# A change to a kernel

A Trainium2 kernel in Tile. Each change is traced through the code before it is run; then its result is given, and at the end why.

## The inputs

From the reference program:

~~~python
D_MODEL = 1024
BATCH = 1
SEQ = 128
DEPTH = 2
DEC_BATCH = 1
DEC_SEQ = 512
PAST_LEN = 128
GRID_W = 64
Q_BLOCK = 128
HEAD_DIM = 64
GA_HEADS = 8
GA_KV_HEADS = 2
NA_HEADS = 8
NA_WIN_ROWS = 8
NA_WIN_COLS = 16
SSM_WIDTH = 512
SSM_GROUP_CH = 16
SSM_GROUPS = SSM_WIDTH // SSM_GROUP_CH
SSM_STATE = 64
D_FF = 2816
N_BRANCH = 3
ROPE_THETA = 10000.0
EPS = 1e-6
STEP_MIN = 1e-3
STEP_MAX = 1e-1
GA_Q_W = GA_HEADS * HEAD_DIM
GA_KV_W = GA_KV_HEADS * HEAD_DIM
NA_W = NA_HEADS * HEAD_DIM
IN_SPLITS = (GA_Q_W, GA_KV_W, GA_KV_W, SSM_WIDTH, NA_W, NA_W, NA_W, N_BRANCH * D_MODEL)
IN_WIDTH = GA_Q_W + 2 * GA_KV_W + SSM_WIDTH + 3 * NA_W + N_BRANCH * D_MODEL
kernel_name = 'hybrid_flow_trunk_step'
~~~

The reference program's inputs, by name, type and shape:

~~~text
x_prompt: float32 [1, 128, 1024]
x_sample: float32 [1, 512, 1024]
c: float32 [1, 1024]
cache_ga_k: float32 [1, 2, 128, 2, 64]
cache_ga_v: float32 [1, 2, 128, 2, 64]
cache_na_k: float32 [1, 2, 128, 8, 64]
cache_na_v: float32 [1, 2, 128, 8, 64]
state_ssm_re: float32 [1, 2, 2, 32, 64]
state_ssm_im: float32 [1, 2, 2, 32, 64]
c_ctx: float32 [1024]
w_mod: float32 [2, 1024, 6144]
b_mod: float32 [2, 6144]
norm_g: float32 [2, 4, 1024]
w_in: float32 [2, 1024, 5888]
qk_norm_g: float32 [2, 2, 64]
na_rpb: float32 [2, 8, 15, 31]
ssm_lam_re: float32 [2, 2, 32, 64]
ssm_lam_im: float32 [2, 2, 32, 64]
ssm_log_step: float32 [2, 2, 32]
ssm_b_re: float32 [2, 2, 32, 64, 16]
ssm_b_im: float32 [2, 2, 32, 64, 16]
ssm_c_re: float32 [2, 2, 32, 16, 64]
ssm_c_im: float32 [2, 2, 32, 16, 64]
ssm_d: float32 [2, 512]
w_glu: float32 [2, 512, 512]
w_br_a: float32 [2, 512, 1024]
w_br_b: float32 [2, 512, 1024]
w_br_c: float32 [2, 512, 1024]
w_out: float32 [2, 1024, 1024]
w_up: float32 [2, 1024, 5632]
conv_w: float32 [2, 3, 5632]
conv_b: float32 [2, 5632]
w_down: float32 [2, 2816, 1024]
~~~

## The kernel

This version passes the check below. Parts that the changes do not touch are left out, as marked.

~~~python
from contextlib import ExitStack
import numpy as np
import concourse.bass as bass
import concourse.tile as tile
from concourse import mybir
from concourse.masks import make_identity
F = mybir.dt.float32
R = mybir.dt.float32r
I32 = mybir.dt.int32
ALU = mybir.AluOpType
AF = mybir.ActivationFunctionType
AX = mybir.AxisListType
NL = 2
D = 1024
NT = 640
HA = 384
EPS = 1e-6
NFF = 22
CP = 643
MAGIC = 12582912.0
INV_2PI = 0.15915494309189535
PI_C1 = 6.28125
PI_C2 = 0.0019350051879882812
PI_C3 = 3.019916050561733e-07
HALF_PI = 1.5707963267948966
PI_MAX = 3.1415925
RSQ_C = float(2.0 ** -64.5 / 2.0886)
HALVES = ((0, HA), (HA, NT - HA))
B_LRE, B_LIM, B_LST, B_H0, B_SD, B_CW, B_CB, B_BM, B_NG, NBLOB = (
    0, 64, 128, 192, 256, 260, 392, 436, 484, 516)
AHEAD = (14, 12)
EARLY = (4, 2)
HALF_U = (0, 4)
HALF_UP = 5
KEEP = {8: 7, NFF: 3}
GROUPS = {8: ((0, 1), (2,), (3, 4)), NFF: ((0, 1, 2), (3, 4))}
ORDER = {8: (range(8), range(1, 8), (1, 2, 7, 6, 5, 4, 3, 0)), NFF: (range(NFF), range(NFF - 1, -1, -1))}
NCH = NL * (134 + sum(k - n for k, n in KEEP.items()))
class Trunk:
    def __init__(self, tc, A, O):
        self.tc, self.nc, self.A, self.O = tc, tc.nc, A, O
        self.held, self.place = {}, {}
        self.keys, self.kept = [], {}
    def top(self):
        return self.tc.high_priority()
    def run_all(self, gen):
        for _ in gen:
            pass
    def weave(self, gen, bg, rate):
        due = 0.0
        for _ in gen:
            due += rate
            while due >= 1.0:
                next(bg, None)
                due -= 1.0
            yield
        yield from bg
    def ps(self):
        self.n_ps += 1
        if self.n_ps % 3 == 0 and not self.apart:
            return self.m1()
        return self.p_mm.tile([128, 512], F, tag="mm", name="mm", bufs=2)
    def m1(self):
        return self.p_m1.tile([128, 512], F, tag="m1", name="m1")
    def tq(self):
        return self.p_tq.tile([128, 512], F, tag="tq", name="tq")
    def px(self):
        return self.p_mx.tile([128, 512], F, tag="mx", name="mx")
    def tp(self, name="tp"):
        return self.p_tp.tile([128, 512], F, tag="tp", name=name)
    def tt(self, out, a, b, op):
        return self.nc.vector.tensor_tensor(out=out, in0=a, in1=b, op=op)
    def mul(self, out, a, b):
        self.tt(out, a, b, ALU.mult)
    def add(self, out, a, b):
        self.tt(out, a, b, ALU.add)
    def sub(self, out, a, b):
        return self.tt(out, a, b, ALU.subtract)
    def ts(self, out, a, s1, op0, s2=None, op1=None):
        if op1 is None:
            self.nc.vector.tensor_scalar(out=out, in0=a, scalar1=s1, scalar2=None, op0=op0)
        else:
            self.nc.vector.tensor_scalar(out=out, in0=a, scalar1=s1, scalar2=s2, op0=op0, op1=op1)
    def stt(self, out, a, s, b, op0, op1):
        self.nc.vector.scalar_tensor_tensor(out=out, in0=a, scalar=s, in1=b, op0=op0, op1=op1)
    def cpy(self, out, a):
        self.nc.vector.tensor_copy(out=out, in_=a)
    def act(self, out, a, func=AF.Copy, scale=None, bias=None, accum=None):
        kw = {}
        if scale is not None:
            kw["scale"] = scale
        if bias is not None:
            kw["bias"] = bias
        if accum is not None:
            kw["accum_out"] = accum
        return self.nc.scalar.activation(out=out, in_=a, func=func, **kw)
    def memset(self, out, value):
        self.nc.vector.memset(out, value)
    def dma(self, out, in_):
        return self.nc.sync.dma_start(out=out, in_=in_)
    def st(self, shape, tag):
        return self.p_st.tile(shape, F, tag=tag, name=tag)
    def split(self, hi, lo, src, scale=None):
        if scale is None:
            return self.act(hi, src), self.sub(lo, src, hi.bitcast(F))
        else:
            self.act(hi, src, scale=scale)
            self.stt(lo, src, scale, hi.bitcast(F), ALU.mult, ALU.subtract)
    def rsqrt(self, ss, n, count, tag):
        ms, y, t = (self.st([128, n], f"rs{x}{tag}") for x in "myt")
        self.ts(ms, ss, 1.0 / count, ALU.mult, EPS, ALU.add)
        self.nc.vector.tensor_scalar(
            out=t.bitcast(I32), in0=ms.bitcast(I32), scalar1=1, scalar2=0x7FFFFFFF,
            op0=ALU.logical_shift_right, op1=ALU.bitwise_xor)
        self.ts(y, t, RSQ_C, ALU.mult)
        for _ in range(3):
            self.stt(t, y, -0.5, y, ALU.mult, ALU.mult)
            self.mul(t, t, ms)
            self.stt(y, t, 1.5, y, ALU.add, ALU.mult)
        return y
    def ws_init(self):
        self.third = None
        self.n_load = self.n_prep = self.n_use = 0
        self.raw_t, self.hl_t = {}, {}
    def ws_load(self, upto):
        while self.n_load < min(upto, NCH):
            if self.n_load in self.hl_t:
                self.n_load += 1
                continue
            pool = self.p_raw
            if self.third is not None and self.n_load % 3 == 2:
                pool = self.third
            t = pool.tile([128, 1024], F, tag="raw", name="raw")
            self.last_ws = self.dma(t, self.A["wst"][self.n_load])
            self.raw_t[self.n_load] = t
            self.n_load += 1
    def ws_prep(self, upto):
        while self.n_prep < min(upto, NCH):
            i = self.n_prep
            self.ws_load(i + 1)
            if i not in self.hl_t:
                if i in self.place:
                    hi, lo = self.place.pop(i)
                else:
                    hi = self.p_hi.tile([128, 1024], R, tag="hi", name="hi")
                    lo = self.p_lo.tile([128, 1024], R, tag="lo", name="lo")
# ... lines 147 to 153 left out
    def ws_early(self, first, n, pool):
        for i in range(first, first + n):
            raw = self.p_raw.tile([128, 1024], F, tag="raw", name="raw")
            self.dma(raw, self.A["wst"][i])
            self.hl_t[i] = [pool.tile([128, 1024], R, tag=f"{x}{i % 2}", name=f"e{x}") for x in ("hi", "lo")]
            self.split(*self.hl_t[i], raw)
    def ws_next(self, *key):
        i = self.n_use
        self.keys.append(key)
        with self.top():
            self.ws_prep(i + 3)
            self.ws_load(i + 5)
        self.n_use += 1
        return self.hl_t.pop(i)
    def w_view(self, K, *key):
        return [t.rearrange("p (k c) -> p k c", k=K) for t in self.ws_next(*key)]
    def w_pair(self, *key):
        t2 = [t.rearrange("p (j k c) -> p j k c", j=2, k=4) for t in self.ws_next(*key)]
        return [[t[:, j] for t in t2] for j in range(2)]
    def mm(self, out, lhsT, rhs, start, stop):
        return self.nc.tensor.matmul(out=out, lhsT=lhsT, rhs=rhs, start=start, stop=stop)
    def transpose(self, out, in_):
        return self.nc.tensor.transpose(out, in_, self.ident)
    def fm_half(self, out, w, a, K, c, n):
        wh, wl = w
        for k in range(K):
            ah, al = (x[:, c:c + n] for x in a(k))
            self.mm(out, wh[:, k, :], ah, k == 0, False)
            self.mm(out, wh[:, k, :], al, False, False)
            self.last_mm = self.mm(out, wl[:, k, :], ah, False, k == K - 1)
    def fm_quarters(self, items):
        banks = (self.ps(), self.ps(), self.ps(), self.tq())
        W = [self.w_view(8, *key) for key, _ in items]
# ... lines 187 to 199 left out
    def fm_run(self, items, skew=0):
        order = [(i, hf) for hf in range(2) for i in range(skew)]
        order += [(i, hf) for i in range(skew, len(items)) for hf in range(2)]
        W, hs = {}, self.h
        for i, hf in order:
            key, evac = items[i]
            if i not in W:
# ... lines 207 to 215 left out
    def tm_run(self, name, l, kper, n, evac):
        outs = [self.px() if t < 2 else self.ps() for t in range(5)]
        for k0 in range(0, 8, kper):
            hi, lo = self.w_view(kper, name, l, k0 // kper)
            for j in range(kper):
                k = k0 + j
                for t, o in enumerate(outs):
                    a = slice(t * 128, t * 128 + 128)
                    self.mm(o[:, :n], self.h[0][:, k, a], hi[:, j, :], k == 0, False)
                    self.mm(o[:, :n], self.h[0][:, k, a], lo[:, j, :], False, False)
# ... lines 226 to 230 left out
    def run(self):
        with ExitStack() as es:
# ... lines 233 to 240 left out
            self.p_lo = self.pool(es, "lo", 3)
            self.p_h = self.pool(es, "h")
            self.p_s = self.pool(es, "slots")
            self.extra()
            self.setup()
            for l in range(NL):
                self.mixer(l)
                self.mix_out(l)
                self.ffn(l)
            self.es_skew.close()
            self.es_x.close()
    def extra(self):
        es = self.es_x = ExitStack()
        self.p_mx = self.pool(es, "mx", 2, space=bass.MemoryType.PSUM)
        self.p_tq = self.pool(es, "tq", space=bass.MemoryType.PSUM)
        self.p_m1 = self.pool(es, "m1", space=bass.MemoryType.PSUM)
        self.apart = False
    def pool(self, es, name, bufs=1, **kw):
        return es.enter_context(self.tc.tile_pool(name=name, bufs=bufs, **kw))
    def scratch(self):
        return self.p_d.tile([128, 1024], F, tag="scratch", name="scratch")
    def slot_m(self, dt=F):
        return self.p_s.tile([128, 8, NT], dt, tag="m", name="m")
    def slot_a(self, shape, dt=F):
        return self.p_s.tile(shape, dt, tag="a", name="a")
    def slot_v(self):
        return self.p_s.tile([128, 6, NT], F, tag="v", name="v")
    def alloc_h(self):
        self.h = [self.p_h.tile([128, 8, NT], R, tag=f"h{i}", name="h") for i in range(2)]
    def setup(self):
        nc, A, c = self.nc, self.A, self.p_c
        dt = lambda shape, name: self.p_d.tile(shape, F, name=name)
# ... lines 273 to 283 left out
        cc = c.tile([128, 16], F, name="cc")
        self.dma(cc, A["cc"])
        self.sgn = c.tile([128, 1], F, name="sgn")
        self.dmask = c.tile([128, 16], F, name="dmask")
        self.ident = c.tile([128, 128], F, name="ident")
# ... lines 289 to 291 left out
        self.scv = c.tile([128, 8, 32], F, name="scv")
# ... lines 293 to 297 left out
        with ExitStack() as es:
# ... lines 299 to 301 left out
            def load(i):
                vec, half = i % 2, i // 2
                t = pool.tile([128, 8, 512], F, tag="wm", name="wm", bufs=3)
                src = A["wmod"][0, vec].rearrange("k p c -> p k c")
                for k in (0, 4):
                    self.first = self.dma(t[:, k:k + 4], src[:, k:k + 4, half * 512:half * 512 + 512])
                wm.append(t)
            self.load_blob(0)
            self.dma(self.sgn, A["sgn"])
            self.dma(self.dmask, A["dmask"])
            self.es_pre = ExitStack()
            self.p_s5 = self.pool(self.es_pre, "s5pre", side="right")
            pre = self.s5_bases(0)
            next(pre)
# ... lines 316 to 326 left out
            def unit(i):
                acc = accs[i] = self.px()
                for k in range(8):
                    for q in range(4):
                        self.mm(acc[32 * q:32 * q + 32, 0:128], self.scv[:, k, :],
                                wm[i][:, k, q * 128:q * 128 + 128], k == 0, k == 7)
            def columns(i):
                self.mod_columns(0, i % 2, accs[i], 128, slice(4 * (i // 2), 4 * (i // 2) + 4), pool)
            for t in range(5):
                self.act(junk[:, 0:D], xs[:, t], AF.Square, accum=ss[:, t:t + 1])
            rs = self.rsqrt(ss, 5, D, "5")
            for t in range(5):
                self.ts(xs[:, t], xs[:, t], rs[:, t:t + 1], ALU.mult)
                for q in range(2):
# ... lines 341 to 348 left out
                    else:
                        self.act(o, v)
            def hidden(c0, c1, k):
                r = slice(c0, c0 + c1)
                for s, q in ((0, slice(0, 128)), (1, slice(max(c0, 128), c0 + c1))):
                    if s or c0 == 0:
                        sh, gsc = (self.modc[0][:, i, s, k:k + 1] for i in range(2))
                        x, hi = xT[:, k, q], self.h[0][:, k, q]
                        if c0:
                            self.act(x, x, AF.Identity, scale=gsc, bias=sh)
                            continue
                        y = self.act(hi, x, AF.Identity, scale=gsc, bias=sh)
                        self.ts(x, x, gsc, ALU.mult, sh, ALU.add)
                if c0:
                    y = self.act(self.h[0][:, k, r], xT[:, k, r])
                return y, self.sub(self.h[1][:, k, r], xT[:, k, r], self.h[0][:, k, r].bitcast(F))
            after = [turned]
            for half in range(2):
                with ExitStack() as order:
                    for x in after:
                        order.enter_context(self.tc.issue_after(x.ins))
                    for i in (2 * half, 2 * half + 1):
                        unit(i)
                    for i in (2 * half, 2 * half + 1):
                        columns(i)
                if half == 0:
                    self.ws_prep(2)
                for c0, c1 in HALVES:
                    for k in range(4 * half, 4 * half + 4):
                        after = hidden(c0, c1, k)
                with self.tc.issue_after(after[1].ins):
                    for _ in range(4 if half == 0 else 12):
# ... lines 381 to 385 left out
    def load_blob(self, l):
        t = self.p_c.tile([128, NBLOB], F, tag=f"blob{l}", name=f"blob{l}")
        self.dma(t, self.A["blob"][l])
        self.blob[l] = t
        self.modc[l] = self.p_c.tile([128, 6, 2, 8], F, tag=f"modc{l}", name=f"modc{l}")
    def mod_columns(self, l, vec, acc, n, kb, pool):
        sb = pool.tile([128, 128], F, tag="ad", name="adsb")
        self.act(sb, acc[:, :n])
        self.transpose(acc[:, 256:384], sb)
        self.mod_store(l, vec, acc, n, kb)
    def mod_store(self, l, vec, acc, n, kb):
        nb = n // 128
        src = acc[:, 256:256 + n].rearrange("p (b q r) -> p b q r", b=nb, r=32)[:, :, :, 0:2]
        dst = self.modc[l][:, vec, :, kb].rearrange("p s (q b) -> p b q s", b=nb)
        col = lambda c0: (self.blob[l][:, c0:c0 + 8][:, kb].rearrange("p (q b) -> p b q", b=nb)
                          .unsqueeze(3).to_broadcast([128, nb, 4, 2]))
        self.add(dst, src, col(B_BM + vec * 8))
        if vec in (1, 4):
            self.ts(dst, dst, 1.0, ALU.add)
            self.mul(dst, dst, col(B_NG + 8 * (0 if vec == 1 else 2)))
    def adaln(self, todo, pool, bank, size, bufs):
# ... lines 407 to 409 left out
        def load():
            i = next(chunks, None)
            if i is not None:
                raws.append(pool.tile([128, 1024], F, tag="ar", name="ar", bufs=bufs))
                self.dma(raws[-1], self.A["wmod"][i])
        for _ in range(bufs - size):
            load()
        for l, v, ks in groups:
            for _ in ks:
                load()
                yield
            ts = [(k, raws.pop(0)) for k in ks]
            acc = bank()
            with self.top(), ExitStack() as es:
                es.enter_context(self.tc.issue_after(self.last_mm.ins))
                for i, (k, t) in enumerate(ts[-1:] + ts[:-1]):
                    for q in range(4):
                        x = self.mm(acc[32 * q:32 * q + 32, 0:256], self.scv[:, k, :], t[:, q * 256:q * 256 + 256],
                                    i == 0, i == len(ks) - 1)
                    if i == 0:
                        es.enter_context(self.tc.issue_after(x.ins))
                if ks[0] == 0:
                    part = pool.tile([128, 256], F, tag="ap", name="ap")
# ... lines 433 to 437 left out
            if v in (2, 5):
                gb = pool.tile([128, 1024], F, tag="ar", name="gb", bufs=bufs)[:, 0:512].rearrange("p (j c) -> p j c", j=2)
# ... lines 440 to 445 left out
            for c in (0, 128):
                self.transpose(acc[:, 256 + c:384 + c], part[:, c:c + 128])
            self.mod_store(l, v, acc, 256, slice(0, 8))
    def norm_in(self, t, xt, xn, rs, l, which):
        self.act(xn, xt, scale=rs)
        s = 0 if t == 0 else 1
        sh, gsc = (self.modc[l][:, 3 * which + i, s, :] for i in range(2))
        h32 = self.p_t.tile([128, 8, 128], F, tag="h32", name="h32", bufs=2)
# ... lines 454 to 468 left out
    def tails(self, outs, xt, nxt):
        n, cp = len(outs), {}
        ss = self.st([128, 3, 2], "ss1")
        with self.top():
            for i, (t, o) in enumerate(outs.items()):
                cp[t] = self.p_t.tile([128, D], F, tag="cp", name="cp", bufs=3)
                for hf in range(2):
                    c = slice(hf * 512, hf * 512 + 512)
                    junk = self.p_t.tile([128, 512], F, tag="jk", name="jk")
                    self.act(junk, o[hf], AF.Square, accum=ss[:, i, hf:hf + 1])
                    self.mul(cp[t][:, c], o[hf], self.gg[0 if t == 0 else 1][:, c])
        s2, s3 = self.st([128, 3], "ss2"), self.st([128, 3], "ss3")
        self.add(s2[:, :n], ss[:, :n, 0], ss[:, :n, 1])
        rs = self.rsqrt(s2[:, :n], n, D, "1")
        for i, t in enumerate(outs):
            if nxt is None:
                for hf in range(2):
                    c = slice(hf * 512, hf * 512 + 512)
                    self.stt(xt[t][:, c], cp[t][:, c], rs[:, i:i + 1], xt[t][:, c], ALU.mult, ALU.add)
                    self.dma(self.O["y"][t][:, c], xt[t][:, c])
            else:
                self.stt(xt[t], cp[t], rs[:, i:i + 1], xt[t], ALU.mult, ALU.add)
                self.dma(self.xd[t], xt[t])
                self.act(cp[t], xt[t], AF.Square, accum=s3[:, i:i + 1])
        if nxt is not None:
            rs = self.rsqrt(s3[:, :n], n, D, "1")
            for i, t in enumerate(outs):
                self.mark = self.norm_in(t, xt[t], cp[t], rs[:, i:i + 1], *nxt)
    def tok_down(self, name, l, K, src, tiles, outs, order, last):
        parts, order = {}, list(order)
        def tiles_of(k):
            return (0, 1, 2) if K == 8 and k == 0 and tiles == (0, 1) else tiles
        def prep(i):
            if i < len(order):
                k = order[i]
                ts = tiles_of(k)
                c0, n = ts[0] * 128, len(ts) * 128
                hi = self.p_sp.tile([128, HA], R, tag="sph", name="sph")
                lo = self.p_sp.tile([128, HA], R, tag="spl", name="spl")
                s, sc = src(k, c0, n)
                self.split(hi[:, :n], lo[:, :n], s, sc)
                parts[k] = hi, lo
        def flags(t):
            self.n_mm[t] = self.n_mm.get(t, 0) + 1
            return self.n_mm[t] == 1, self.n_mm[t] == K
        n_end = len(order) - 2 * last
        prep(0)
        for i, k in enumerate(order[:n_end]):
            prep(i + 1)
            if k in self.kept:
                hi, lo = self.kept[k]
            else:
                hi, lo = self.ws_next(name, l, k)
                if tiles[0] == 0 and k >= K - KEEP[K]:
                    self.kept[k] = hi, lo
            ph, pl = parts.pop(k)
            with ExitStack() as es:
                if K == 8 and tiles[0] == 3 and i == 6:
                    es.enter_context(self.tc.issue_after(self.turned.ins))
                ts = tiles_of(k)
                for t in ts:
                    a = slice((t - ts[0]) * 128, (t - ts[0] + 1) * 128)
                    first, final = flags(t)
                    for o, c in zip(outs[t], (slice(0, 512), slice(512, 1024))):
                        self.mm(o, ph[:, a], hi[:, c], first, False)
                        self.mm(o, ph[:, a], lo[:, c], False, False)
                    for o, c in zip(outs[t], (slice(0, 512), slice(512, 1024))):
                        self.mm(o, pl[:, a], hi[:, c], False, final)
            yield
        if last:
            ops = []
            for i, k in enumerate(order[n_end:]):
                prep(n_end + i)
                ops.append((*self.ws_next(name, l, k), *parts.pop(k)))
            with ExitStack() as es:
                for t in tiles:
                    a = slice((t - tiles[0]) * 128, (t - tiles[0] + 1) * 128)
                    for o, c in zip(outs[t], (slice(0, 512), slice(512, 1024))):
                        for n, (hi, lo, ph, pl) in enumerate(ops):
                            self.mm(o, ph[:, a], hi[:, c], False, False)
                            self.mm(o, ph[:, a], lo[:, c], False, False)
                            x = self.mm(o, pl[:, a], hi[:, c], False, n == len(ops) - 1)
                        es.enter_context(self.tc.issue_after(x.ins))
    def out_phase(self, name, K, src, l, which, nxt):
        if which == 0:
            room = [self.slot_a([128, 5, 1024], R), self.p_s.tile([128, 3, 1024], R, tag="v", name="keep")]
            room = [r[:, i] for r in room for i in range(r.shape[1])]
            self.place = {self.n_use + 3 + i: room[2 * i:2 * i + 2] for i in range(4)}
        self.es_skew = ExitStack()
        self.p_sp = self.pool(self.es_skew, "sp", 2 if nxt else 3, side="right")
        if nxt is None:
            self.p_raw = self.pool(self.es_skew, "rawl", 4, side="right")
        else:
            p_skew = self.pool(self.es_skew, "skew", side="right")
            if K == NFF:
                self.third = self.pool(self.es_skew, "third", side="right")
            first = self.n_use + 2 * K - KEEP[K]
            ahead = {8: (1, 3), NFF: (8, 12)}[K]
        with ExitStack() as es:
            self.p_t = self.pool(es, "tail", side="right")
            self.gg = [self.p_t.tile([128, D], F, tag=f"gg{s}", name="gg") for s in range(2)]
            xsrc = [self.A["x"][t] for t in range(5)] if (l, which) == (0, 0) else self.xd
            if nxt is not None:
                self.alloc_h()
            self.kept, self.n_mm, outs = {}, {}, {}
            for tiles, order in zip(GROUPS[K], ORDER[K]):
                ps, px, tq = self.ps, self.px, self.tq
# ... lines 576 to 578 left out
                    banks = {0: (ps, ps, ps, px, px, tq), 3: (ps, ps, ps, px)}
                b = [f() for f in banks[tiles[0]]]
                for i in range(len(b) // 2):
                    outs[tiles[0] + i] = b[2 * i:2 * i + 2]
                xt = {t: self.p_t.tile([128, D], F, tag="x", name="xt", bufs=3) for t in tiles}
                last = nxt is None and tiles[0] == 3
                for i, _ in enumerate(self.tok_down(name, l, K, src, tiles, outs, order, last)):
                    with self.tc.issue_after(self.last_ws.ins):
                        if tiles[0] == 0 and i in (1, 2):
                            self.dma(self.gg[i - 1], self.ggd[l][which][i - 1].to_broadcast([128, D]))
                        if i == {0: 4, 2: 0, 3: 0}[tiles[0]]:
                            for t in tiles:
                                self.dma(xt[t], xsrc[t])
                    if nxt is not None and tiles[0] == 0 and i in ahead:
                        self.ws_early(first + ahead.index(i), 1, p_skew)
                for ts in [tiles] if nxt is not None else [(t,) for t in tiles]:
                    self.tails({t: outs[t] for t in ts}, xt, nxt)
                if tiles[-1] == 2 and nxt is not None:
                    self.held = {i: self.mark for i in range(first, first + 8)}
            self.third = None
    def mixer(self, l):
        with ExitStack() as ey:
            p_y = self.pool(ey, "y")
            with ExitStack() as ek, ExitStack() as ec:
                p_z = self.pool(ek, "z")
                zt = p_z.tile([128, 5, NT], F, tag="zt", name="zt")
                va = p_z.tile([128, 6, 128], F, tag="va", name="va")
                HS = self.slot_a([128, 82, 2, 32])
                U = self.slot_v().rearrange("p a (b c) -> p a b c", c=80) if l else self.U0
                self.run_all(self.zu(l, U))
                if l:
                    self.es_skew.close()
                with self.top():
                    self.s5_sums(l, U, HS)
                if l == 0:
                    with ExitStack() as et:
                        self.run_all(self.s5_taps(0, self.tq, self.pool(et, "taps", side="right")))
                    self.es_pre.close()
                p_k = self.pool(ek, "kst")
                p_q = self.pool(ek, "ga")
                with ExitStack() as eb:
                    p_b = self.pool(eb, "s5b", side="right")
                    with self.top():
                        self.s5_scan(l, p_z, HS)
# ... lines 623 to 641 left out
                with ExitStack() as eg:
                    G = self.glu(l, self.pool(eg, "gelu", side="right"))
# ... lines 644 to 647 left out
            with ExitStack() as en:
                p_na = self.pool(en, "na")
                self.VN = self.p_s.tile([128, 6, 512], F, tag="v", name="vn")
# ... lines 651 to 653 left out
    def dense_gqa(self, l, G):
        yield from self.br(l, 1, lambda k: (G[:, 0, k], G[:, 1, k]))
        self.Ga = self.slot_a([128, 8, NT])
        for j in range(8):
            self.dma(self.Ga[:, j], self.gd[0][j])
    def gates(self, l, pool):
        items = []
        for b, js in ((1, range(8)), (0, range(8)), (2, range(EARLY[l]))):
            for j in js:
                def evac(half, ps, c, n, b=b, j=j):
                    if b == 1:
                        self.act(self.M[:, j, c:c + n], ps, AF.Tanh, scale=0.5)
                        return
                    t = pool.tile([128, n], F, tag=f"gst{half}", name="gst")
                    self.act(t, ps, AF.Tanh, scale=0.5)
                    self.dma(self.gd[b][j][:, c:c + n], t)
                items.append((("gate", l, b, j), evac))
        return self.fm_run(items)
    def mix_out(self, l):
        M = self.M
        self.out_phase("w_out", 8, lambda k, c, n: (M[:, k, c:c + n], 0.5), l, 0, (l, 1))
    def zu(self, l, U):
        items = self.zu_items(l, U)
        if l == 0:
            yield from self.zu0
            items = items[2:]
        yield from self.fm_run(items, HALF_U[l])
    def zu_items(self, l, U):
        items = []
        for j in range(4):
            def evac(half, ps, c, n, j=j):
                u = U[:, j]
                self.act(u[:, :, c // 8:(c + n) // 8].rearrange("p t c -> p c t"),
                         ps.rearrange("p (c t) -> p c t", t=8))
                if half == 1:
                    self.dma(self.ud[j].rearrange("t p c -> p t c"), u)
            items.append((("zu", l, j), evac))
        return items
    def zqkv(self, l, zt, va):
        def copy(t, dst, src):
            if t % 2:
                self.cpy(dst, src)
            else:
                self.act(dst, src)
        def ev_q(t, o):
            copy(t, zt[:, t, 0:512], o)
        def ev_kv(t, o):
            self.act(zt[:, t, 512:640], o[:, 0:128])
            copy(t, va[:, t], o[:, 128:256])
            if t == 0:
                self.dma(self.O["ga_v"][l], va[:, 0])
        self.dma(va[:, 5], self.A["cva"][l])
        return self.tm_run("zq", l, 2, 512, ev_q), self.tm_run("zkv", l, 4, 256, ev_kv)
    def nv(self, l, VN):
        def evac(t, o):
            self.act(VN[:, t], o)
            if t == 0:
                self.dma(self.O["na_v"][l], VN[:, 0])
        self.dma(VN[:, 5], self.A["cvn"][l])
        return self.tm_run("nv", l, 2, 512, evac)
    def gate(self, l, b, dst, js=range(8)):
        items = []
        for j in js:
            def evac(half, ps, c, n, j=j):
                self.act(dst[:, j, c:c + n], ps, AF.Tanh, scale=0.5)
            items.append((("gate", l, b, j), evac))
        return self.fm_run(items)
    def br(self, l, b, y, G=None):
        M = self.M
# ... lines 723 to 737 left out
    def scores(self, out, q, k, klo, qv, kv):
        self.mm(out, qv(q), kv(k), True, False)
        self.mm(out, qv(q), kv(klo), False, True)
    def transpose_P(self, parts, pool, npt):
        pt = []
        for g in range(0, len(parts), 4):
            n = len(parts[g:g + 4])
            tp = self.tp("PT")
            for i, x in enumerate(parts[g:g + 4]):
                self.transpose(tp[:, i * 128:i * 128 + 128], x)
            sb = pool.tile([128, 512], F, tag="PT", name="PT", bufs=npt)
            self.act(sb[:, :n * 128], tp[:, :n * 128])
            pt.extend(sb[:, i * 128:i * 128 + 128] for i in range(n))
        return pt
    def softmax(self, P, src, nk):
        m, sm, r = (self.st([128, 2], x) for x in ("mx", "sm", "rc"))
        for hh in range(2):
            c = slice(hh, hh + 1)
            wide = len(src[hh].shape) == 3
            self.nc.vector.tensor_reduce(out=m[:, c], in_=src[hh], axis=AX.XY if wide else AX.X, op=ALU.max, negate=True)
            o = P[:, hh, :nk]
            self.act(o.rearrange("p (b c) -> p b c", b=2) if wide else o, src[hh], AF.Exp, bias=m[:, c],
                     accum=sm[:, c])
            self.nc.vector.reciprocal(out=r[:, c], in_=sm[:, c])
            self.ts(P[:, hh, :nk], P[:, hh, :nk], r[:, c], ALU.mult)
    def pv(self, o, units, v):
        with ExitStack() as es:
            first = True
            for u in range(len(units) - 1, -1, -1):
                tiles, pt = units[u]
                n = len(tiles)
                for i in range(n - 1, -1, -1):
                    for hh in range(2):
# ... lines 771 to 776 left out
    def gqa(self, pool, p_sc, zt, va):
        for p in range(4):
            q = self.stack(pool, zt, p)
            for t in (1, 2, 3, 4, 0):
                self.gqa_unit(pool, p_sc, p, t, q, va)
                yield
    def gqa_prep(self, l, pool, p_y, zt):
        nc, A = self.nc, self.A
        tab = p_y.tile([128, 5, 512], F, tag="y1", name="ropes")
        jk = tab[:, 3:5].rearrange("p a b -> p (a b)")[:, 0:NT]
        rope = tab[:, 0].rearrange("p (s t d) -> p s t d", s=2, t=4)
        GC, GS = (tab[:, i].rearrange("p (t q d) -> p t q d", t=4, q=2) for i in (1, 2))
# ... lines 789 to 792 left out
        kst = self.kst = pool.tile([128, 4, 768], R, tag="kst", name="kst")
# ... lines 794 to 824 left out
        for b, c, n in b:
            for kv in range(2):
                r = slice(kv * 64, kv * 64 + 64)
                for o in (0, 64):
                    hi, lo = (kst[o:o + 64, i + kv, c:c + n] for i in (0, 2))
                    self.act(hi, b[r, :n])
                    self.sub(lo, b[r, :n], hi.bitcast(F))
        hi, lo = (kst[:, i:i + 2, 640:768] for i in (0, 2))
        self.act(hi, ck2)
        self.sub(lo, ck2, hi.bitcast(F))
        self.ya = p_y.tile([128, 4, NT], F, tag="y1", name="ya")
    def transposed(self, zt, c0, bank):
        b = []
        for ts in ((0, 1, 2, 3), (4,)):
            b.append(bank())
            for t in ts:
                self.transpose(b[-1][:, (t % 4) * 128:(t % 4 + 1) * 128], zt[:, t, c0:c0 + 128])
        return (b[0], 0, 512), (b[1], 512, 128)
    def stack(self, pool, zt, p):
        q = pool.tile([128, 2, NT], R, tag="qst", name="qst")
        r0 = 64 * (p // 2)
        for b, c, n in self.transposed(zt, p * 128, self.tp):
            for hh in range(2):
                r = slice(hh * 64, hh * 64 + 64)
                hi, lo = slice(r0, r0 + 64), slice(64 - r0, 128 - r0)
                self.act(q[hi, hh, c:c + n], b[r, :n], scale=0.125)
                self.stt(q[lo, hh, c:c + n], b[r, :n], 0.125, q[hi, hh, c:c + n].bitcast(F), ALU.mult, ALU.subtract)
        return q
    def gqa_unit(self, pool, p_sc, p, t, q, va):
# ... lines 854 to 858 left out
        for hh in range(2):
            sc.append(p_sc.tile([128, 1024], F, tag="sc", name="sc"))
            for a, c0, n in ((0, 128, 320), (512, 448, 320)) if t else ((0, 0, 128),):
                self.scores(sc[hh][:, a:a + n], q[:, hh], k, klo, qv, lambda x: x[:, c0:c0 + n])
        P = pool.tile([128, 2, 640], F, tag="P", name="P", bufs=2)
        self.softmax(P, [x.rearrange("p (b c) -> p b c", b=2)[:, :, :320] if t else x[:, :128] for x in sc], nk)
# ... lines 865 to 869 left out
    def neighbourhood(self, l, p_na, p_y, Ga):
        ops = self.na_operands(0, p_na)
        self.nmask = p_na.tile([128, 2, 256], F, tag="nmask", name="nmask")
        self.dma(self.nmask, self.A["nmask"])
        yield from self.na_proj(l, 0, ops)
        ya = self.na_parts(1, p_na)
        for p in range(4):
            self.split(*ya(p), self.ya[:, p])
        yc = p_y.tile([128, 4, NT], F, tag="y1", name="yc")
        self.na_pair(p_na, yc, 0, ops)
        yield from self.br(l, 0, ya, Ga)
        Gc = self.slot_a([128, 8, NT])
# ... lines 882 to 884 left out
        for p, js in ((1, ()), (2, late[:2]), (3, late[2:])):
            ops = self.na_operands(p, p_na)
            yield from self.na_proj(l, p, ops)
            self.na_pair(p_na, yc, p, ops)
            yield from self.gate(l, 2, Gc, js)
        ycr = self.na_parts(0, p_na)
# ... lines 891 to 893 left out
    def na_pair(self, pool, yc, p, ops):
        q, kk, bias, _, _ = ops
        due = []
        for b in (4, 0, 1, 2, 3):
# ... lines 898 to 900 left out
            def kv(x):
                if b == 3:
                    return x[:, 128:896].rearrange("p (u v) -> p u v", v=128)[:, 0::2, :]
                c0 = (128, 256, 512, 0, 0)[b]
                return x[:, c0:c0 + nk]
            P = pool.tile([128, 2, 384], F, tag="P", name="Pn", bufs=2)
# ... lines 907 to 935 left out
    def na_bias(self, l):
        rp = self.A["rpbp"]
        td = self.scratch().rearrange("p c -> (p c)")[0:122880].rearrange("(q h k) -> q h k", h=8, k=480)
        for q0, n, o in ((0, 8, 8), (8, 8, -16), (16, 16, 0)):
            src = bass.AP(tensor=rp.tensor, offset=rp[l].offset + 23 + o, ap=[[64, 120], [-1, n], [1, 32]])
            self.dma(td[q0:q0 + n].rearrange("q h (d k) -> (h d) q k", k=32), src)
        for kind in range(2):
            for part in range(2):
                q0 = 16 + part * 8 if kind == 0 else 8 - part * 8
                t8 = td[q0:q0 + 8, :, 224:480]
                src = bass.AP(tensor=t8.tensor, offset=t8.offset, ap=[[480, 64], [-32, 8], [1, 256]])
                self.dma(self.bx[kind][part * 64:part * 64 + 64].rearrange("(r q) h k -> (q h) r k", r=8), src)
    def na_tiles(self, i, pool, dt=R):
        return (pool.tile([128, 4992], R, tag=f"set{i}", name="set"),
                pool.tile([128, 1408], dt, tag=f"sf{i}", name="sf"))
    def na_operands(self, p, pool):
        t, f = self.na_tiles(p % 2, pool, F)
        kk = t[:, 0:3584].rearrange("p (i c) -> p i c", i=4)
        q = [t[:, 3584 + i * 704:4288 + i * 704] for i in range(2)]
        ck2 = f[:, 1024:1280].rearrange("p (h k) -> p h k", h=2)
        return q, kk, f[:, 0:1024].rearrange("p (h i k) -> p h i k", h=2, i=2), ck2, f[:, 1280:1408]
    def na_parts(self, i, pool):
        t, f = (x[:, :n].rearrange("p (i k c) -> p i k c", i=2, c=NT)
                for x, n in zip(self.na_tiles(i, pool), (3840, 1280)))
        return lambda k: [t[:, i, k] if k < 3 else f[:, i, 0] for i in range(2)]
    def na_proj(self, l, p, ops):
        q, kk, bias, ck2, kc = ops
        for hh in range(2):
# ... lines 964 to 967 left out
        def evac_q(half, ps, c, n):
            for hh in range(2):
                r, o = slice(hh * 64, hh * 64 + 64), slice(64 - hh * 64, 128 - hh * 64)
                for s, w, d in ((0, n, c), (128, 64, NT))[:2 - half]:
                    src, hi = ps[r, s:s + w], q[hh][r, d:d + w]
                    self.act(hi, src, scale=0.125)
                    self.stt(q[hh][o, d:d + w], src, 0.125, hi.bitcast(F), ALU.mult, ALU.subtract)
# ... lines 975 to 992 left out
    def s5_params(self, l, pool):
        nc, blob = self.nc, self.blob[l]
        lre, lim, lst = (blob[:, o:o + 64] for o in (B_LRE, B_LIM, B_LST))
        tmp = pool.tile([128, 11, 64], F, tag="tmp", name="s5t")
# ... lines 997 to 1001 left out
        PW = pool.tile([128, 2, 9, 64], F, tag="PW", name="PW")
# ... lines 1003 to 1017 left out
        W = pool.tile([128, 4, 64], F, tag="W", name="W")
# ... lines 1019 to 1041 left out
        A8 = self.p_c.tile([128, 3, 32], F, tag=f"A8{l}", name="A8")
# ... lines 1043 to 1047 left out
    def s5_bbar(self, sp, blk, pool):
        W = self.w4.rearrange("p i (d g) -> p i d g", d=2)
        wv = lambda i: W[:, i, :, blk * 8:blk * 8 + 8].unsqueeze(3).to_broadcast([128, 2, 8, 16])
        x = pool.tile([128, 2, 8, 16], F, tag="bx", name="bx")
        out = []
        for n, (a, b, op) in enumerate(((0, 3, ALU.add), (2, 1, ALU.subtract))):
            o = pool.tile([128, 2, 8, 16], F, tag=f"bS{n}", name="bS")
            self.mul(o, wv(a), sp[:, n])
            self.mul(x, wv(b), sp[:, 1 - n])
            self.tt(o, o, x, op)
            out.append(o)
        return out
    def pw_view(self, ri, d, g0, n, ks):
        v = self.pw[:, ri, ks, d * 32 + g0:d * 32 + g0 + n].rearrange("p k g -> p g k")
        return v.unsqueeze(3).to_broadcast(list(v.shape) + [16])
    def s5_bases(self, l):
# ... lines 1064 to 1067 left out
        for blk in range(4):
            sps.append(pool.tile([128, 2, 2, 8, 16], F, tag="s5p", name="s5p", bufs=2))
# ... lines 1070 to 1073 left out
        for blk in range(4):
            sp = sps[blk]
            bS, bSp = self.s5_bbar(sp, blk, pool)
            bz = pool.tile([128, 2, 4, 2, 32], F, tag=f"bz{blk}", name="bz")
# ... lines 1078 to 1082 left out
            for d in range(2):
                for hf in range(2):
# ... lines 1085 to 1089 left out
                    BT = pool.tile([128, 512], F, tag="BT", name="BT", bufs=2)
# ... lines 1091 to 1093 left out
    def s5_product(self, pool, blk, d, hf, n, ks, r, im, room=None):
        gs = slice(hf * 4, hf * 4 + 4)
        t2 = pool.tile([128, 4, 9, 16], F, tag="pr2", name="pr2")[:, :, 0:n]
        o = (room or pool).tile([128, 4, 9, 16], F, tag="pr", name="pr", bufs=2)[:, :, 0:n]
        bc = lambda x: x[:, d, gs].unsqueeze(2).to_broadcast([128, 4, n, 16])
        self.mul(o, self.pw_view(0, d, blk * 8 + hf * 4, 4, ks), bc(r))
        self.mul(t2, self.pw_view(1, d, blk * 8 + hf * 4, 4, ks), bc(im))
        self.add(o, o, t2)
        return o
    def s5_taps(self, l, bank, room):
        pool = self.p_s5
        for blk in range(4):
            sp = pool.tile([128, 2, 2, 8, 16], F, tag="s5p", name="s5p", bufs=2)
            self.dma(sp.rearrange("p a d g h -> p (a d g h)"), self.A["s5p"][l, blk][:, 512:1024])
            cS = pool.tile([128, 2, 2, 8, 16], F, tag="cS", name="cS")
# ... lines 1109 to 1111 left out
            for d in range(2):
                for hf in range(2):
                    ks = slice(0, 9) if d == 0 else slice(8, None, -1)
                    CL = self.s5_product(pool, blk, d, hf, 9, ks, cS[:, 0], cS[:, 1], d and room).rearrange("p g k h -> p g (k h)")
# ... lines 1116 to 1128 left out
            Kc = pool.tile([128, 15, 16], F, tag="Kc", name="Kc")
# ... lines 1130 to 1138 left out
    def s5_pre(self, l, es, bank):
        self.p_s5 = self.pool(es, "s5pre", side="right")
        room = self.pool(es, "taps", side="right")
        yield from self.s5_bases(l)
        yield from self.s5_taps(l, bank, room)
    def u_load(self, U, blk, g0=0, n=8):
        src = self.ud[blk].rearrange("t (h g) c -> (t h) g c", g=8)
        self.dma(U, src[:, g0:g0 + n])
        return U
    def s5_sums(self, l, us, HS):
        self.memset(HS[:, 0], 0.0)
        self.cpy(HS[:, 17].rearrange("p r g -> p (r g)"), self.blob[l][:, B_H0:B_H0 + 64])
        bts = self.p_s.tile([128, 10, 4, 128], F, tag="m", name="bts")
        for i in range(0, 16, 2):
            blk, d = i // 4, i // 2 % 2
            if i % 4 == 0:
                U = self.u_load(us[:, 4 + blk % 2], blk)
            E = []
# ... lines 1157 to 1182 left out
    def s5_scan(self, l, pool, HS):
        a8 = self.a8[l]
        for s in range(64):
            n = 2 if s < 16 else 1
            cur, nxt = (HS[:, s + o::17][:, :2] if n == 2 else HS[:, s + 17 + o:s + 18 + o] for o in (0, 1))
            x, y = (pool.tile([128, 2, 2, 32], F, tag="sx", name="sx", bufs=2)[:, :n] for _ in range(2))
            self.mul(x, cur, a8[:, 0].unsqueeze(1).unsqueeze(1).to_broadcast([128, n, 2, 32]))
            self.mul(y, cur[:, :, ::-1], a8[:, 1:3].unsqueeze(1).to_broadcast([128, n, 2, 32]))
            self.add(nxt, nxt, x)
            self.add(nxt, nxt, y)
    def s5_states(self, blk, hf, pool, HS):
        HK = pool.tile([128, 2, 2, 2, 80], F, tag="HK", name="HK", bufs=2)
# ... lines 1195 to 1209 left out
    def s5_out(self, l, pool, HS):
        ring = self.slot_v().rearrange("p a b -> p (a b)")
        for blk in range(4):
            md = self.md[blk].rearrange("t h g c -> (t h) g c")
            dst = self.yd[blk].rearrange("t (h g) c -> (t h) g c", g=8)
            for hf in range(2):
                CL = [ring[:, 1152 * hf + 576 * d:1152 * hf + 576 * d + 576] for d in range(2)]
                for d in range(2):
                    self.dma(CL[d], self.cd[blk][d][:, hf])
                CL = [x.rearrange("p (g c) -> p g c", g=4) for x in CL]
                Mt = ring[:, 2304 + 512 * hf:2816 + 512 * hf].rearrange("p (g c) -> p g c", g=4)
                self.dma(Mt, md[:, hf * 4:hf * 4 + 4])
                U = self.u_load(pool.tile([128, 4, 80], F, tag="U", name="U", bufs=2), blk, hf * 4, 4)
                HK = self.s5_states(blk, hf, pool, HS)
# ... lines 1224 to 1229 left out
                ys = pool.tile([128, 320], F, tag="ys", name="ys", bufs=2)
                q = pool.tile([128, 320], F, tag="ys", name="q", bufs=2)
# ... lines 1232 to 1239 left out
    def natural(self, y, c=0, n=NT):
        return y.rearrange("p (t c) -> p c t", t=8)[:, c // 8:(c + n) // 8]
    def glu(self, l, pool):
        yp = self.slot_v()[:, 0:4]
        G = self.slot_a([128, 2, 4, NT], R)
# ... lines 1245 to 1251 left out
        for c, n in HALVES:
            for j in range(4):
                ps = self.ps()
                with self.top():
                    self.fm_half(ps[:, :n], w[j], lambda k: (G[:, 0, k], G[:, 1, k]), 4, c, n)
                    th = pool.tile([128, HA], F, tag="th", name="ths", bufs=2)[:, :n]
# ... lines 1258 to 1264 left out
    def ffn(self, l):
# ... lines 1266 to 1271 left out
        with ExitStack() as es:
# ... lines 1273 to 1277 left out
            for i in range(3):
                us.append(p_u.tile([128, CP], F, tag=f"u{i}", name="u"))
# ... lines 1280 to 1299 left out
        last = l + 1 == NL
        self.out_phase("w_down", NFF, lambda k, c, n: (f(k)[:, c:c + n], None), l, 1, None if last else (l + 1, 0))
    def up_phase(self, l, f, us, pool, blob, ahead):
        items = []
        for i in range(2 * NFF):
            j, g = divmod(i, 2)
            ci = j + NFF * g
            def evac(half, ps, c, n, i=i, ci=ci, g=g, j=j):
# ... lines 1308 to 1313 left out
                cv = pool.tile([128, CP], F, tag=f"c{g}{j % 2}", name="c")
# ... lines 1315 to 1329 left out
PERM = np.arange(512).reshape(8, 8, 8).transpose(1, 0, 2).reshape(-1)
SWAP = np.arange(512).reshape(4, 8, 16).transpose(0, 2, 1).reshape(-1)
OUTS = {"y": (5, 128, 1024), "ga_k": (2, 128, 128), "ga_v": (2, 128, 128), "na_kt": (2, 4, 128, 128),
        "na_v": (2, 128, 512), "ssm": (2, 128, 64)}
INS = {"x": (5, 128, 1024), "cc": (128, 16), "wmod": (NL, 6, 8, 128, 1024), "gb": (NL, 2, 128, 2, 256),
# ... lines 1335 to 1337 left out
def rope_tables():
    t = np.arange(512)
    pos = np.stack([t // 64, t % 64]).astype(np.float32)
    inv = (np.float32(10000.0) ** (-np.arange(16, dtype=np.float32) / np.float32(16))).astype(np.float32)
    ang = pos[:, :, None] * inv
    cos, sin = np.cos(ang).astype(np.float32), np.sin(ang).astype(np.float32)
    c, s = np.zeros((2, 512, 2, 2, 16), np.float32)
    for a in range(2):
        for f in range(2):
            c[:, a, f], s[:, a, f] = cos[a], sin[a] * (2 * f - 1)
    return np.stack([v.reshape(512, 64)[PERM].reshape(4, 128, 64) for v in (c, s)]).transpose(2, 0, 1, 3)
def na_mask():
    m = np.full((128, 2, 8, 32), -1e30, np.float32)
    for p in range(128):
        part, c = divmod(p, 64)
        first = part * 8 + c % 8
        m[p, 0, :, first:first + 16] = 0
        m[p, 1, :, 16 - 16 * part:32 - 16 * part] = 0
    return m.reshape(128, 2, 256)
def fm(w):
    return w.reshape(-1, 128, w.shape[1]).transpose(1, 0, 2).reshape(128, -1)
# ... lines 1359 to 1363 left out
        c0, c1, n = {"zq": (0, 512, 256), "zkv": (512, 768, 512), "nv": (2304, 2816, 256)}[name]
# ... lines 1365 to 1381 left out
def lay_out(inputs, keys):
    f = lambda k: np.asarray(inputs[k])
    A = {}
# ... lines 1385 to 1424 left out
    A["dmask"] = np.tile(np.eye(16, dtype=np.float32), (8, 1))
    return {k: np.ascontiguousarray(v) for k, v in A.items()}
def kernel(**inputs):
# ... lines 1428 to 1430 left out
    A = {k: nc.dram_tensor(f"in_{k}", v, F, kind="ExternalInput").ap() for k, v in INS.items()}
    O = {k: nc.dram_tensor(f"out_{k}", v, F, kind="ExternalOutput").ap() for k, v in OUTS.items()}
# ... lines 1433 to 1447 left out
~~~

## The check

Each version is built for the chip and then run in the instruction-level simulator with its race detector on. The run must end, and the outputs must be finite and agree with the reference within bounds. A version can fail by a data race, a semaphore race, a deadlock, NaN or inf, wrong values, a read of memory that it has not written, or a refusal by the build. The simulator fills memory that was never written with NaN and refuses most reads of bytes that still belong to an earlier tile. Tile gives a tile its slot at its first write; tiles of one tag take their slots in the order in which the code first writes them, while other ready work may be reordered; a deadlock over slots is found when the kernel is built. The race detector takes semaphore waits and drains, with what follows from them, as order. Queue order serves between TensorE's matmuls and transposes, except in the row-tile case below; on another engine it does not order a compute instruction's write after an earlier compute instruction's read, whatever the distance. It also counts as data races, when nothing orders them, two engines on one PSUM bank and 32-partition quadrant, reads included; two matmuls from different row tiles of one tiling mode into one bank and quadrant; and two Pool instructions in which different Q7 cores both read or both write the same 16 partitions, the cores being counted from each operand's start partition. A wait on an engine's compute instruction covers its earlier compute instructions. Most reads of SBUF or PSUM bytes last written under another tensor's name are refused, padding included.

## Change 1, to the kernel above

~~~diff
--- before.py
+++ after.py
@@ -482,8 +482,8 @@
         rs = self.rsqrt(s2[:, :n], n, D, "1")
         for i, t in enumerate(outs):
             if nxt is None:
-                for hf in range(2):
-                    c = slice(hf * 512, hf * 512 + 512)
+                for c0, c1 in ((0, 512), (512, 1024)) if t < 4 else ((0, 512), (512, 768), (768, 1024)):
+                    c = slice(c0, c1)
                     self.stt(xt[t][:, c], cp[t][:, c], rs[:, i:i + 1], xt[t][:, c], ALU.mult, ALU.add)
                     self.dma(self.O["y"][t][:, c], xt[t][:, c])
             else:
@@ -511,7 +511,7 @@
         def flags(t):
             self.n_mm[t] = self.n_mm.get(t, 0) + 1
             return self.n_mm[t] == 1, self.n_mm[t] == K
-        n_end = len(order) - 2 * last
+        n_end = len(order) - (KEEP[K] + 1) * last
         prep(0)
         for i, k in enumerate(order[:n_end]):
             prep(i + 1)
@@ -539,7 +539,8 @@
             ops = []
             for i, k in enumerate(order[n_end:]):
                 prep(n_end + i)
-                ops.append((*self.ws_next(name, l, k), *parts.pop(k)))
+                w = self.kept[k] if k in self.kept else self.ws_next(name, l, k)
+                ops.append((*w, *parts.pop(k)))
             with ExitStack() as es:
                 for t in tiles:
                     a = slice((t - tiles[0]) * 128, (t - tiles[0] + 1) * 128)
@@ -555,7 +556,7 @@
             room = [r[:, i] for r in room for i in range(r.shape[1])]
             self.place = {self.n_use + 3 + i: room[2 * i:2 * i + 2] for i in range(4)}
         self.es_skew = ExitStack()
-        self.p_sp = self.pool(self.es_skew, "sp", 2 if nxt else 3, side="right")
+        self.p_sp = self.pool(self.es_skew, "sp", 2 if nxt else KEEP[K] + 2, side="right")
         if nxt is None:
             self.p_raw = self.pool(self.es_skew, "rawl", 4, side="right")
         else:
@@ -582,6 +583,8 @@
                     outs[tiles[0] + i] = b[2 * i:2 * i + 2]
                 xt = {t: self.p_t.tile([128, D], F, tag="x", name="xt", bufs=3) for t in tiles}
                 last = nxt is None and tiles[0] == 3
+                if last:
+                    order = (*range(K - KEEP[K] - 1, -1, -1), *range(K - KEEP[K], K))
                 for i, _ in enumerate(self.tok_down(name, l, K, src, tiles, outs, order, last)):
                     with self.tc.issue_after(self.last_ws.ins):
                         if tiles[0] == 0 and i in (1, 2):
~~~

### Trace

1. The diff, hunk by hunk.
   - `tails`, `nxt is None` branch: tile 4 is finished in column pieces 512, 256, 256 instead of 512, 512. Touches `xt`, `cp`, `O["y"]`.
   - `tok_down`: `n_end` becomes `len(order) - (KEEP[K] + 1) * last`. With K = NFF = 22 and KEEP = 3 it goes from 20 to 18.
   - `tok_down`, `last` branch: weights come from `self.kept` where k is in it, else from `ws_next`.
   - `out_phase`: pool `sp` (tags `sph`, `spl`) goes from 3 to 5 buffers when `nxt` is None.
   - `out_phase`: the last group's order changes from `range(21, -1, -1)` to 18, 17, ..., 0, 19, 20, 21.

2. Tails. For t = 4 the slices (0,512), (512,768), (768,1024) cover 1024 columns without overlap. Each piece is one `scalar_tensor_tensor` on SBUF operands with a `[128,1]` scalar `rs`, then a DMA of the same columns. `cp[t]` is written in full by the two `self.mul` calls before that, and `xt[t]` is loaded in full by `self.dma(xt[t], xsrc[t])`. Each DMA depends on its own `stt`. Tile 3 takes the old split. Closed.

3. Which phases are changed? `last = nxt is None and tiles[0] == 3` holds only for w_down of layer 1, second group (tiles 3, 4). With `last` False, `n_end = len(order)` as before, and K = 8 keeps its path. The `order` assignment sits in the loop over `GROUPS`, after `order` is unpacked, so it replaces only this group's order. Closed.

4. Accumulation flags with the new order. In the loop, k = 18 is first: `flags(3)` gives count 1, so `first` is True on the hi matmul for each of the two column banks. Counts reach 18 at k = 1, so `final` stays False. The `ops` branch then issues k = 0, 19, 20, 21 with start False, and `n == len(ops) - 1` stops at n = 3, k = 21. That is 18 + 4 = 22 contributions, each k once. The sum is complete.

5. Order of the weight stream. Group 1 (tiles 0, 1, 2) calls `ws_next` for k = 0..21. Group 2 before: k = 21, 20, 19 hit `self.kept`, then `ws_next` for 18..0. After: `ws_next` for 18..1 in the loop, 0 in the tail, and 19, 20, 21 from `kept`. The keys come in the same sequence, 22 + 19 chunks, which matches `sum(k - n ...)` in `NCH` (22 - 3 = 19 for NFF). The chunk contents and count stay right.

6. Activation pieces in `sp`. At i = 17, `prep(18)` makes the pair for k = 0. The tail calls `prep(18)` again and replaces it in `parts`; the first pair is then written and not read, so it releases at once. Then `prep(19)`, `prep(20)`, `prep(21)` make pairs for k = 19, 20, 21. Four pairs are live at the end, with the spare one free and k = 1 retiring: five slots suffice. One slot of `sph` or `spl` is 384 x 4 = 1536 bytes, so growth is 2 x 2 x 1536 = 6144 bytes per partition. The total cannot be formed from the printed lines.

7. Weight slots: how long do the kept tiles live? In group 1, `if tiles[0] == 0 and k >= K - KEEP[K]: self.kept[k] = hi, lo` keeps k = 19, 20, 21. They come from `ws_prep`, whose allocation is `lo = self.p_lo.tile([128, 1024], R, tag="lo", name="lo")`, with `self.p_lo = self.pool(es, "lo", 3)`: three slots. The other source, `self.place`, is filled only `if which == 0`, with chunks `n_use + 3 .. n_use + 6`. Those are k = 3..6 of w_out, popped in that phase, so nothing is left for w_down. `ws_early` fills `hl_t` only when `nxt is not None`, for chunks starting at `n_use + 2 * K - KEEP[K]`, just past a phase. For the last w_out that means the start of ffn, not the end of w_down. So 19, 20 and 21 use ordinary `lo` slots.

8. Slot occupancy by hand. Call the `lo` slots s0, s1, s2, and let k = 19 be in s0, k = 20 in s1, k = 21 in s2. The first writes come in code order through `self.ws_prep(i + 3)`. At `ws_next` for k = 19 the chunks for 19, 20, 21 are prepared. At `ws_next` for k = 20 the prep reaches one chunk further: group 2's k = 18. It needs a `lo` slot for its first write, and the only occupants are 19, 20 and 21.
   - Before the change: group 2 used 21, 20, 19 first. Their last reads came before any matmul on k = 18, so a slot was released and the split of k = 18 could proceed.
   - After the change: the reads of kept 19, 20, 21 for tiles 3 and 4 are in the `ops` loop, `self.mm(o, ph[:, a], lo[:, c], False, False)`, traced after the loop over 18..1.

9. Can a kept tile be released sooner? A release depends on all accessors, and each kept `lo` has an accessor in the tail. Can the tail's matmuls run ahead? For tile t and column half c, the tail first issues the k = 0 matmuls, then 19, 20, 21 into the same bank `o`. These accumulate into the bank which k = 18 opens with start True, so they are ordered behind the matmul of k = 18, whose weights are exactly the split that waits for the slot. The k = 0 operands also need a `lo` slot later in the same tag sequence. The cycle is: `lo` of k = 18 waits for release of `lo` 19, 20 or 21; that release waits for tail matmuls; those wait for the k = 18 matmuls; those read `lo` of k = 18.

10. Could left-out lines supply another slot? Lines 147 to 153 follow the allocation in `ws_prep`, and part of `run` and `ffn` is not printed; the `hi` pool's count is among the unseen lines. The `lo` count of 3 is printed and suffices for the cycle. It agrees with w_out: KEEP[8] = 7 is 4 placed pairs plus 3 pool slots, so the constants were sized for kept tiles filling the pool exactly.

11. Remaining place: PSUM. The banks for tiles 3 and 4 come from the same `b = [f() for f in banks[tiles[0]]]`, and the set is unchanged. Matmuls in the tail go to the same banks on TensorE. No new pair of engines meets in a bank.

12. Weighing. Arithmetic, flags, stream order and output columns hold. The 6144 extra bytes of `sp` leave a small chance of a space refusal that cannot be summed. The certain fault is the slot cycle: three kept `lo` tiles hold all three slots until the tail, while 19 further chunks must pass through the same tag before it. No schedule avoids it, so the forecast is a deadlock over slots, found when the kernel is built.

Verdict before the run: it deadlocks (chance of passing: 4 in 100).

### Result

The version deadlocked.

~~~text
DeadlockException: Deadlock detected!
Tile hi_24710 (needed by I-24712, InstActivation from kernel.py::96) is waiting for a slot of tag 'hi' (without tag= or offset=, a tile's tag is its name) of pool 'hi' (bufs=3); all of that tag's slots are held by hi_24626, hi_24654, hi_24682.
Tile raw_24866 (needed by I-24867, InstDMACopy from kernel.py::100) is waiting for a slot of tag 'raw' (without tag= or offset=, a tile's tag is its name) of pool 'rawl' (bufs=4); all of that tag's slots are held by raw_24658, raw_24686, raw_24714, raw_24738.
Tile sph_24948 (needed by I-24950, InstActivation from kernel.py::96) is waiting for a slot of tag 'sph' (without tag= or offset=, a tile's tag is its name) of pool 'sp' (bufs=5); all of that tag's slots are held by sph_24854, sph_24858, sph_24882, sph_24904, sph_24926.
If the tiles on a line above must be live at the same time, raise bufs= for their tag or give some of them another tag.
  line 1436, in kernel: with tile.TileContext(nc, schedule_with_timeline_sim=True) as tc:
~~~

## Trying a fix

Steps 8 and 9 found this cycle for `lo`. The message shows its twin: `hi_24710` lacks a slot of pool `hi` (bufs=3), held by `hi_24626`, `hi_24654`, `hi_24682`. The `raw` and `sph` lines follow from it. Both kept halves need room elsewhere.

~~~diff
--- before.py
+++ after.py
@@ -556,4 +556,7 @@
             room = [r[:, i] for r in room for i in range(r.shape[1])]
             self.place = {self.n_use + 3 + i: room[2 * i:2 * i + 2] for i in range(4)}
+        elif nxt is None:
+            room = [self.p_h.tile([128, KEEP[K], 1024], R, tag=f"h{i}", name="keep") for i in range(2)]
+            self.place = {self.n_use + K - KEEP[K] + i: [r[:, i] for r in room] for i in range(KEEP[K])}
         self.es_skew = ExitStack()
         self.p_sp = self.pool(self.es_skew, "sp", 2 if nxt else KEEP[K] + 2, side="right")
~~~

Chunks 19 to 21 move into `h0` and `h1`, idle because this phase skips `alloc_h`; 12288 bytes fit each 20480-byte slot. All three `hi` and `lo` slots then stream. The phase pools `sp` and `rawl` take 31744 bytes, against 34816 for `sp`, `skew`, `third` and `h32` in the earlier w_down, so space likely holds. The remaining risk is a use of `h` or a placement rule in left-out lines, which seems small. Chance of passing: 87 in 100.

The patched version passed the check.

The pass confirms that the slot deadlock is gone and that the phase fits in memory; the patched version was not run on a chip. The patch cures the fault for the check and keeps every hunk of the change. It gives up only the idle room of `h0` and `h1` in the last `w_down`. No hunk was tested alone, and that no left-out line reads `h` there rests on the pass.

## Why change 1 failed

The rule, from Tile's slot semantics, is that a tile waits at its first write until a slot of its tag is released, and a release waits for all of the tile's accessors. Before the change, group 2 read the kept pairs of k = 21, 20, 19 first. Those reads did not depend on k = 18, so the slots came free and the waiting split of k = 18 could proceed. After the change those reads lie behind the matmuls of k = 18, which need that split.

On a chip. The build stops while the instructions are being ordered, so no program exists and nothing reaches a chip.

The trace in hindsight. Steps 8 and 9 decided it: three kept pairs fill three slots, and their release lies behind the matmuls of k = 18. The recount agrees: `n_end` 18, 18 + 4 = 22 contributions per bank, 22 + 19 = 41 chunks, and 6144 more bytes in `sp`.

Step 10 left the `hi` count open; the message shows `bufs=3` and names `hi`, which `split` writes before `lo`. Step 11's banks rest partly on left-out lines. Step 12's space doubt is settled by the patched version, which keeps the five `sp` buffers and adds no room beyond the `h0` and `h1` slots. Its pass also fits the split output pieces, the flags and the repeated `prep(18)`, though none of these was run alone.

To carry over. When a loop's order is changed so that kept tiles are read last, count the slots of their tag against the tiles that must still pass through that tag before those reads. If kept tiles fill every slot and their last reads depend on those other tiles, the build deadlocks; more slots for the tag, another tag or room elsewhere for some of the tiles, or earlier reads are cures.
